# A change to a kernel

A Trainium2 kernel in Tile for eight cores. Each change is traced through the code before it is run; then its result is given, and at the end why.

## The inputs

From the reference program:

~~~python
D_MODEL = 1024
BATCH = 1
SEQ = 1024
DEPTH = 1
DEC_BATCH = 1
DEC_SEQ = 256
PAST_LEN = 128
D_PLE = 256
D_CONV = D_MODEL // 2
D_RWKV = D_MODEL // 2
HEAD_SIZE = 64
N_HEADS = D_RWKV // HEAD_SIZE
LORA_W = 64
LORA_A = 64
LORA_G = 128
D_FF = 11 * D_MODEL // 4
NORM_EPS = 1e-6
GN_EPS = HEAD_SIZE * 1e-5
IN_SIZES = (D_CONV, D_CONV, D_CONV, D_RWKV, D_RWKV, D_RWKV,
            LORA_W + LORA_A, LORA_W + LORA_A, LORA_G, D_MODEL, D_MODEL)
IN_COLS = sum(IN_SIZES)
kernel_name = 'hybrid_bidir_conv_rwkv7_encoder'
_drawn_inputs = setup_float32
def setup_float32(seed: int = 0) -> dict:
    key = jax.random.key(0)
    ks = iter(jax.random.split(key, 48))
    L = DEPTH
    def nrm(shape, scale):
        return scale * jax.random.normal(next(ks), shape, jnp.float32)
    def gain(shape):
        return 1.0 + nrm(shape, 0.05)
    return {
        'x_prompt': nrm((BATCH, SEQ, D_MODEL), 1.0),
        'x_sample': nrm((DEC_BATCH, DEC_SEQ, D_MODEL), 1.0),
        'p_prompt': nrm((DEPTH, BATCH, SEQ, D_PLE), 1.0),
        'p_sample': nrm((DEPTH, DEC_BATCH, DEC_SEQ, D_PLE), 1.0),
        'norm_mix_pre': gain((L, D_MODEL)),
        'norm_mix_post': gain((L, D_MODEL)),
        'norm_ffn_pre': gain((L, D_MODEL)),
        'norm_ffn_post': gain((L, D_MODEL)),
        'norm_ple_post': gain((L, D_MODEL)),
        'w_in': nrm((L, D_MODEL, IN_COLS), D_MODEL ** -0.5),
        'conv_w': nrm((L, 3, D_CONV), 3 ** -0.5),
        'conv_b': nrm((L, D_CONV), 0.02),
        'w_branch_a': nrm((L, D_CONV, D_MODEL), D_CONV ** -0.5),
        'shift_mu': jax.random.uniform(next(ks), (L, 2, LORA_W + LORA_A), jnp.float32, 0.2, 0.8),
        'decay_w0': -3.0 + nrm((L, 2, D_RWKV), 1.5),
        'decay_w2': nrm((L, 2, LORA_W, D_RWKV), 0.1),
        'iclr_a0': nrm((L, 2, D_RWKV), 0.5),
        'iclr_a2': nrm((L, 2, LORA_A, D_RWKV), LORA_A ** -0.5),
        'gate_g2': nrm((L, LORA_G, D_RWKV), LORA_G ** -0.5),
        'k_k': 0.85 + nrm((L, D_RWKV), 0.05),
        'k_a': 1.0 + nrm((L, D_RWKV), 0.05),
        'r_k': nrm((L, N_HEADS, HEAD_SIZE), 0.1),
        'gn_w': gain((L, D_RWKV)),
        'gn_b': nrm((L, D_RWKV), 0.02),
        'w_branch_b': nrm((L, D_RWKV, D_MODEL), D_RWKV ** -0.5),
        'w_out': nrm((L, D_MODEL, D_MODEL), D_MODEL ** -0.5),
        'w_up': nrm((L, D_MODEL, 2 * D_FF), D_MODEL ** -0.5),
        'ffn_conv_w': nrm((L, 3, 2 * D_FF), 3 ** -0.5),
        'ffn_conv_b': nrm((L, 2 * D_FF), 0.02),
        'w_down': nrm((L, D_FF, D_MODEL), D_FF ** -0.5),
        'w_ple': nrm((L, D_PLE, D_MODEL), D_PLE ** -0.5),
        'w_ple_gate': nrm((L, D_MODEL, D_MODEL), D_MODEL ** -0.5),
    }
def setup_float32(seed=0):
    import zlib
    import numpy as np
    out = dict(_drawn_inputs(seed))
    spreads = {}
    factors = {'conv_b': 4.466,
     'decay_w2': 3.699,
     'k_k': 3.633,
     'k_a': 3.395,
     'gn_w': 3.322,
     'gn_b': 8.0,
     'ffn_conv_b': 3.845}
    for name, (base, spread) in spreads.items():
        noise = np.random.default_rng([zlib.crc32(name.encode()), seed]).standard_normal(out[name].shape)
        drawn = base * np.exp(spread * noise) if base else spread * noise
        out[name] = __import__('jax').numpy.asarray(drawn.astype(out[name].dtype))
    for name, factor in factors.items():
        out[name] = (out[name] * factor).astype(out[name].dtype)
    return out
def setup_inputs():
    return {k: jnp.asarray(v).astype(jnp.bfloat16) for k, v in setup_float32(0).items()}
~~~

## The kernel

This version passes the check below. Parts that the changes do not touch are left out, as marked.

~~~python
import contextlib
import math
import ml_dtypes
import numpy as np
import concourse.bass as bass
from concourse import mybir
BF = mybir.dt.bfloat16
F32 = mybir.dt.float32
I32 = mybir.dt.int32
ACT = mybir.ActivationFunctionType
ALU = mybir.AluOpType
AX = mybir.AxisListType
P = 128
KO = 8
CDEC = math.exp(-0.5)
UW = 1288
NL = 166
LH = 168
NF = 164
def input_shard_spec():
    h8 = ("core_a", "core_b", "hbm")
    return {
# ... lines 23 to 41 left out
    def put(name, a):
        nonlocal off
        a = np.asarray(a, dtype=np.float32).reshape(128, -1)
        cols[name] = (off, off + a.shape[1])
        parts.append(a)
        off += a.shape[1]
# ... lines 48 to 71 left out
def _mask_table():
    m = np.ones((8, 40, 1), dtype=np.float32)
    m[0, 0:2] = 0
    m[7, 2:4] = 0
    m[0, 4:6] = 0
    m[7, 38:40] = 0
    return m.reshape(8 * 40, 1).astype(ml_dtypes.bfloat16)
def kernel(tc, ins, outs):
    nc = tc.nc
    V, S, G, T, SY = nc.vector, nc.scalar, nc.gpsimd, nc.tensor, nc.sync
# ... lines 82 to 84 left out
    CW = ctab.shape[1]
    pid_s = nc.sync.partition_id()
    RG = [list(range(8))]
    def preload(name):
        tc.keep_in_program_order(S.preload_act_table_set(name))
    def tt(eng, out, a, b, op):
        return eng.tensor_tensor(out, a, b, op)
    def rsqrt_newton(pool, out, x, shape, tag, iters=2):
        y = pool.tile(shape, F32, name=f"nwy_{tag}", tag=f"nwy{shape[-1]}", bufs=2)
        t = pool.tile(shape, F32, name=f"nwt_{tag}", tag=f"nwt{shape[-1]}", bufs=2)
        V.tensor_scalar(y[:].bitcast(I32), x.bitcast(I32), 1, None, ALU.logical_shift_right)
        V.tensor_scalar(y[:].bitcast(I32), y[:].bitcast(I32), -1.0, float(0x5F3759DF), ALU.mult, ALU.add)
        for it in range(iters):
            V.scalar_tensor_tensor(t[:], x, -0.5, y[:], ALU.mult, ALU.mult)
            tt(V, t[:], t[:], y[:], ALU.mult)
            dst = out if it == iters - 1 else y[:]
            V.scalar_tensor_tensor(dst, t[:], 1.5, y[:], ALU.add, ALU.mult)
# ... lines 102 to 106 left out
    ):
        cyc = [0]
        def psw(shape, dt=F32):
            return psp.tile(shape, dt, name="psw", tag="w", bufs=5)
        def psd(shape, dt=F32):
            return psp.tile(shape, dt, name="psd", tag="d", bufs=3)
        def psx(shape, dt=F32):
            cyc[0] += 1
            return psw(shape, dt) if cyc[0] % 8 < 5 else psd(shape, dt)
        ct = pp.tile([P, CW], BF, name="ct")
        def cc(name):
            a, b = ccol[name]
            return ct[:, a:b]
        ident = cc("ident")
        u_own = pp.tile([P, KO, LH], BF, name="u_own")
        yb = pp.tile([P, 4, NL], BF, name="yb", tag="yb")
        tg = pp.tile([P, 16, NL], BF, name="tg")
        ma = pp.tile([P, KO, NL], BF, name="ma")
        xe = pp.tile([P, KO, LH], BF, name="xe")
        xo = xe[:, :, 1:167]
        pT = pp.tile([P, 2, NF], BF, name="pT")
        vec = pp.tile([P, 58], F32, name="vec")
        fcv = pp.tile([P, 4, 44], F32, name="fcv")
        send = pp.tile([P, 8, NL], BF, name="send")
        recv = pp.tile([P, 8, NL], BF, name="recv")
        bcon = pp.tile([P, 4], F32, name="bcon")
        V.memset(bcon[:, 0:1], 1e-6)
        G.memset(send[:], 0.0)
        WB = 5
        wq = []
        def wblk(src3, parts=P, pool=None, tag="wblk", bufs=WB, after=None):
            t = (pool or wp).tile([P, 4096], BF, name="wblk", tag=tag, bufs=bufs)
            a, b = src3.shape[1], src3.shape[2]
            if after is not None:
                S.copy(t[0:1, 0:1], after)
            v = t[0:parts, 0:a * b].rearrange("p (a b) -> p a b", a=a)
            nc.sync.dma_start(out=v, in_=src3)
            return v
        w_in = ins["w_in"][0]
        def win_cols(c0, n):
            return w_in[:, c0:c0 + n].rearrange("(ko ki) n -> ki ko n", ki=P)
        kp_cm = tc.sbuf_pool(name="wkv", bufs=1, side="left")
# ... lines 149 to 151 left out
        if True:
            uT = kp.tile([P, KO, 1280], BF, name="uT", tag="U20")
            xab = kp.tile([P, 2, 1024], BF, name="xab", tag="X0")
            xa, xb = xab[:, 0, :], xab[0:40, 1, :]
            mk = ka.tile([40, 1], BF, name="mk")
# ... lines 157 to 165 left out
            v1 = ka.tile([64, P], BF, name="v1")
            nc.scalar.dma_start(out=v1[0:8, :], in_=ins["norm_mix_pre"][0].rearrange("(r c) -> r c", c=P))
            nc.scalar.dma_start(out=v1[56:58, :], in_=ins["shift_mu"][0])
            wA = kp.tile([P, KO, 576], BF, name="wA", tag="W10")
# ... lines 170 to 172 left out
            xs = kp.tile([P, 10, 1024], BF, name="xs", tag="B20")
# ... lines 174 to 186 left out
            hb = kp.tile([P, 5, 64], BF, name="hb")
# ... lines 188 to 190 left out
            wl2 = ka.tile([P, 2, P], BF, name="wl2")
            brow = ka.tile([P, 2, 2, 64], BF, name="brow")
# ... lines 193 to 198 left out
            g2 = ka.tile([P, 64], BF, name="g2")
            nc.sync.dma_start(out=g2[:], in_=ins["gate_g2"][0])
            v2 = ka.tile([44, 4, P], BF, name="v2")
# ... lines 202 to 207 left out
            xgs = kp.tile([P, 2, KO, LH], BF, name="xgs", tag="X1")
# ... lines 209 to 226 left out
            omu = kp.tile([P, 2], F32, name="omu")
# ... lines 228 to 232 left out
            rso = ka.tile([P, LH], F32, name="rso")
            S.activation(rso[:], ps[:], ACT.Ln, bias=bcon[:, 0:1], scale=1.0 / 1024)
            S.activation(rso[:], rso[:], ACT.Exp, scale=-0.5)
            zn = ka.tile([P, 3, LH], F32, name="zn", tag="th", bufs=2)
            tt(V, zn[:], zps[:], rso[:].unsqueeze(1).to_broadcast([P, 3, LH]), ALU.mult)
            zs = ka.tile([P, 3, NF], BF, name="zs")
            zq = ka.tile([P, 2, NF], F32, name="zq", tag="th", bufs=2)
# ... lines 240 to 246 left out
            zr = ka.tile([P, 8, 3, NF], BF, name="zr")
            with tc.collective(replica_groups=RG, shared_outs=[zr[:]], sems=1) as cx:
                (zsem,) = cx.sems
                inc = cx.remote_dma_broadcast_einops(zr[:].rearrange("p r a f -> p r (a f)"), zs[:].rearrange("p a f -> p (a f)"), remote_sem=zsem, repeat="R p f -> S p R f")
                cx.wait_inc(zsem, inc, acquire=[zr[:]], expected_ns=4500)
            wAs = wA
            for ko in range(KO):
                V.tensor_scalar(wA[:, ko, 0:192], wA[:, ko, 0:192], vec[:, ko:ko + 1], None, ALU.mult)
            ss = kp.tile([P, 10], F32, name="ss")
            rs = kp.tile([P, 10], F32, name="rs")
            rkv = kp.tile([P, 10, 3, 64], BF, name="rkv")
# ... lines 258 to 260 left out
            sig = ka.tile([P, 10, 2, 2, 64], BF, name="sig")
            kkr = ka.tile([P, 10, 64], BF, name="kkr")
            kka = ka.tile([P, 10, 64], BF, name="kka")
            k1 = ka.tile([P, 10, 64], BF, name="k1")
            sq = ka.tile([P, 10, 64], F32, name="sq", tag="sq")
            bv = kp.tile([P, 10, 64], BF, name="bv")
            s10 = ka.tile([P, 10], F32, name="s10")
            rk10 = ka.tile([P, 10], F32, name="rk10")
            b10 = kp.tile([P, 10], F32, name="b10")
            nb = ka.tile([P, 10, 2, 64], BF, name="nb")
            kd = ka.tile([P, 10, 2, 64], BF, name="kd")
            nkk = ka.tile([P, 10, 64], BF, name="nkk")
            asig = sig[:, :, :, 1, :]
            eR = kp.tile([P, 4, 10, 2, 64], BF, name="eR", tag="Z")
            PQKR = ka.tile([P, 4, 10, 2, 64], BF, name="PQKR")
            Q2 = kp.tile([P, 10, 2, 64], BF, name="Q2")
            K2 = kp.tile([P, 10, 2, 64], BF, name="K2")
            X = [kp.tile([P, 2, 10, P], BF, name=f"X{q}", tag=f"X{q}") for q in range(2)]
            TT = kp.tile([P, 10, 4, P], BF, name="TT", tag="W10")
            GM = kp.tile([P, 2, 10, 4, P], BF, name="GM", tag="B20")
            def hbc(q, a, b):
                return hb[:, q, :].unsqueeze(1).to_broadcast([P, b - a, 64])
            def p_rkv(i2s):
                pss = []
                for i2 in i2s:
                    for i in (2 * i2, 2 * i2 + 1):
                        junk = ka.tile([P, 1024], BF, name="junk", tag="junk", bufs=1)
# ... lines 288 to 299 left out
                ms2 = ka.tile([P, b - a], F32, name="ms2", tag="ms2", bufs=2)
# ... lines 301 to 304 left out
            def zl(i, d):
                if i < 8:
                    return zr[:, i, d, 0:128]
                return zsm[:, d, 4 * (i - 8):4 * (i - 7), :].rearrange("p a b -> p (a b)")
            def p_lora(i2s):
                for i2 in i2s:
                    ps = psw([P, 2, 2, 128])
                    for h in range(2):
                        for d in range(2):
                            T.matmul(ps[:, h, d, :], zl(2 * i2 + h, d), wl2[:, d, :], start=True, stop=False)
                            T.matmul(ps[:, h, d, :], cc("ones"), brow[:, d, :, :].rearrange("p a b -> p (a b)"), start=False, stop=True)
                    th = ka.tile([P, 512], F32, name="th", tag="th", bufs=2)
                    S.activation(th[:], ps[:].rearrange("p a b c -> p (a b c)"), ACT.Tanh, scale=0.5)
                    V.tensor_scalar(sig[:, 2 * i2:2 * i2 + 2].rearrange("p i d a n -> p (i d a n)"),
                                    th[:], 0.5, 0.5, ALU.mult, ALU.add)
            def p_kk(a, b):
                n = b - a
                kr = kkr[:, a:b, :]
                tt(V, kr, k_[:, a:b], hbc(0, a, b), ALU.mult)
                tt(V, sq[:, a:b, :], kr, kr, ALU.mult)
                V.tensor_reduce(s10[:, a:b], sq[:, a:b, :], AX.X, ALU.add)
                V.tensor_scalar(s10[:, a:b], s10[:, a:b], 1e-24, None, ALU.max)
                rsqrt_newton(ka, rk10[:, a:b], s10[:, a:b], [P, n], f"kk{a}", iters=3)
                tt(V, kr, kr, rk10[:, a:b].unsqueeze(2).to_broadcast([P, n, 64]), ALU.mult)
                V.tensor_scalar(nkk[:, a:b, :], kr, -1.0, None, ALU.mult)
                tt(V, kka[:, a:b, :], k_[:, a:b], hbc(1, a, b), ALU.mult)
                tt(V, k1[:, a:b, :], k_[:, a:b], kka[:, a:b, :], ALU.subtract)
            def p_dec(a, b):
                for i0 in range(a, b, 4):
                    n = min(4, b - i0)
                    for q, (nm, sc) in enumerate((("tri_i", -CDEC), ("tri_x", -CDEC), ("tri_s", -CDEC))):
                        ps = psw([P, 4, 2, 64])
                        for d in range(2):
                            T.matmul(ps[:, 0:n, d, :], cc(nm + str(d)), sig[:, i0:i0 + n, d, 0, :], start=True, stop=True)
                        dst = eR[:, q, i0:i0 + n].rearrange("p i d n -> p (i d n)")
                        srcp = ps[:, 0:n].rearrange("p i d n -> p (i d n)")
                        S.activation(dst, srcp, ACT.Exp, scale=sc)
                        if q == 0:
                            S.activation(eR[:, 3, i0:i0 + n].rearrange("p i d n -> p (i d n)"), srcp, ACT.Exp, scale=CDEC)
            def p_prod(a, b):
                for d in range(2):
                    tt(V, nb[:, a:b, d, :], nkk[:, a:b], asig[:, a:b, d, :], ALU.mult)
                    tt(V, PQKR[:, 0, a:b, d, :], nb[:, a:b, d, :], eR[:, 3, a:b, d, :], ALU.mult)
                    tt(V, kd[:, a:b, d, :], kka[:, a:b], asig[:, a:b, d, :], ALU.mult)
                    tt(V, kd[:, a:b, d, :], kd[:, a:b, d, :], k1[:, a:b], ALU.add)
                    tt(V, PQKR[:, 1, a:b, d, :], kd[:, a:b, d, :], eR[:, 3, a:b, d, :], ALU.mult)
                    tt(V, PQKR[:, 2, a:b, d, :], kkr[:, a:b], eR[:, 1, a:b, d, :], ALU.mult)
                    tt(V, PQKR[:, 3, a:b, d, :], r_[:, a:b], eR[:, 0, a:b, d, :], ALU.mult)
            def p_tt(a, b):
                for c2 in range(a // 2, b // 2):
                    pt = psw([P, 2, 4, P], BF)
                    for h in range(2):
                        for q in range(4):
                            T.transpose(pt[:, h, q, :], PQKR[:, q, 2 * c2 + h].rearrange("p d n -> p (d n)"), ident)
                    S.copy(TT[:, 2 * c2:2 * c2 + 2], pt[:])
# ... lines 360 to 372 left out
            zsm = ka.tile([P, 3, 8, 32], BF, name="zsm")
# ... lines 374 to 401 left out
            pa_ = ka.tile([P, 256], BF, name="pa_")
            pb_ = ka.tile([32, 256], BF, name="pb_")
# ... lines 404 to 415 left out
            def f_conv(j):
# ... lines 417 to 420 left out
                hs = kp.tile([P, LH], F32, name="hs", tag="hs", bufs=2)
                cv = kp.tile([P, LH], F32, name="cv", tag="cv", bufs=2)
                tm = kp.tile([P, NL], F32, name="tm", tag="tm", bufs=2)
# ... lines 424 to 429 left out
            def f_gate(o0):
                while len(wg) < 4 and len(wg) * 4 < o0 + 3:
                    wg.append(wblk(win_cols(3456 + 512 * len(wg), 512), after=zs[0:1, 2, 0:1] if len(wg) < 2 else None))
                no = min(3, 16 - o0)
                ps = psd([P, 3, NL])
                for o in range(o0, o0 + no):
                    for ko in range(KO):
                        T.matmul(ps[:, o - o0, :], wg[o // 4][:, ko, 128 * (o % 4):128 * (o % 4) + 128], u_own[:, ko, 1:167], start=ko == 0, stop=ko == KO - 1)
                S.activation(tg[:, o0:o0 + no, :], ps[:, 0:no, :], ACT.Tanh, scale=0.5)
            def f_ba(o0):
                if not wa:
                    wa.append(wblk(ins["w_branch_a"][0].rearrange("(ko ki) n -> ki ko n", ki=P)))
                no = min(3, 8 - o0)
                ps = psd([P, 3, NL])
                for o in range(o0, o0 + no):
                    for ko in range(4):
                        T.matmul(ps[:, o - o0, :], wa[0][:, ko, 128 * o:128 * o + 128], yb[:, ko, :], start=ko == 0, stop=ko == 3)
                V.scalar_tensor_tensor(ma[:, o0:o0 + no, :], tg[:, o0:o0 + no, :], 1.0, ps[:, 0:no, :], ALU.add, ALU.mult)
            fills = [lambda j=j: f_conv(j) for j in range(4)] + [lambda o=o: f_gate(o) for o in range(0, 16, 3)] + [lambda o=o: f_ba(o) for o in range(0, 8, 3)]
            def fill():
                if fills:
                    fills.pop(0)()
# ... lines 452 to 460 left out
            gt = kp.tile([P, 10, 64], BF, name="gt")
# ... lines 462 to 466 left out
            rk = ka.tile([P, 10, 64], BF, name="rk", tag="junk", bufs=1)
            rkf = ka.tile([P, 10, 64], F32, name="rkf", tag="sq")
# ... lines 469 to 475 left out
            wmd = kp.tile([P, 10, 2], F32, name="wmd")
            ps = psd([P, 10, 2])
            def step_of(c, d):
                if d == 0:
                    return c
                return 7 - c if c < 8 else 17 - c
# ... lines 482 to 485 left out
            AA = kp.tile([P, 4, 2, 10, P], BF, name="AA", tag="U20")
# ... lines 487 to 502 left out
            ka_cm.__exit__(None, None, None)
            wup = ctx.enter_context(tc.sbuf_pool(name="wup", bufs=1, side="right", reuse_waits="tile"))
            for j in range(7):
                Xi, Xo = X[j % 2], X[(j + 1) % 2]
                Ai, Ao = Ab[j % 2], Ab[(j + 1) % 2]
                ATo = ATb[j % 2]
                def AT(d, c):
                    return GM[:, d, c, 0, :] if j == 0 else ATb[(j + 1) % 2][:, d, c, :]
# ... lines 511 to 532 left out
            XF = X[1]
            zpo = kp.tile([P, 5, 640], F32, name="zpo", tag="Z")
# ... lines 535 to 539 left out
            G.memset(Mbd[:], 0.0)
            tt(G, dg[:], cc("id64").unsqueeze(1).to_broadcast([P, 10, 64]), wmd[:, :, 1:2].to_broadcast([P, 10, 64]), ALU.mult)
            for a, b in ((0, 8), (8, 10)):
                ps = psw([P, 8, 64])
                pn = psw([P, 8, 64])
                for d in range(2):
                    pd = slice(64 * d, 64 * d + 64)
                    for c in range(a, b):
                        j = step_of(c, d) - a
# ... lines 549 to 552 left out
                m = b - a - 1
                tt(V, Nw[:, a:b - 1, :], pn[:, 0:m, :], wmd[:, a + 1:b, 0:1].to_broadcast([P, m, 64]), ALU.mult)
            Sst = kp.tile([P, 10, 64], BF, name="Sst")
            Sall = kp.tile([P, 10, 64], BF, name="Sall")
            G.memset(Sall[:], 0.0)
            preload("natural_log_exp_and_others")
            for a, b in ((0, 8), (8, 10)):
                for j in range(a, b - 1):
                    if j == a:
                        V.tensor_copy(Sst[:, j + 1, :], Nw[:, j, :])
                    else:
                        ps = psw([P, 64])
                        T.matmul(ps[:], Mbd[:, j, :], Sst[:, j, :], start=True, stop=True)
                        V.scalar_tensor_tensor(Sst[:, j + 1, :], ps[:], wmd[:, j + 1, 0:1], Nw[:, j, :], ALU.mult, ALU.add)
                    cb = a + b - 1 - (j + 1)
                    G.tensor_copy(Sall[0:64, j + 1, :], Sst[0:64, j + 1, :])
                    G.tensor_copy(Sall[64:128, cb, :], Sst[64:128, j + 1, :])
            for c0, n in ((8, 2), (0, 4), (4, 4)):
                ps = psw([P, 4, P])
                for d in range(2):
                    for c in range(c0, c0 + n):
                        T.matmul(ps[64 * d:64 * d + 64, c - c0, :], XF[:, d, c, 0:64], GM[:, d, c, 1, :], start=True, stop=True)
                tt(V, Re[:, c0:c0 + n, :], ps[:, 0:n, :], TT[:, c0:c0 + n, 3, :], ALU.add)
            yoall = kp.tile([P, 30, 64], BF, name="yoall", tag="X0")
            for a, b in ((8, 10), (0, 8)):
                n = b - a
                ps = psw([P, 8, 64])
                for c in range(a, b):
                    o = ps[:, c - a, :]
                    T.matmul(o, GM[:, 0, c, 3, :], v_[:, c, :], start=c == a, stop=False)
                    T.matmul(o, GM[:, 1, c, 3, :], v_[:, c, :], start=False, stop=False)
                    T.matmul(o, GM[:, 0, c, 1, :], XF[:, 0, c, 64:128], start=False, stop=False)
# ... lines 585 to 587 left out
                mu = kp.tile([P, 8], F32, name="mu", tag="mu", bufs=2)
                m2 = kp.tile([P, 8], F32, name="m2", tag="m2", bufs=2)
                va = kp.tile([P, 8], F32, name="va", tag="va", bufs=2)
                rv = kp.tile([P, 8], F32, name="rv", tag="rv", bufs=2)
# ... lines 592 to 628 left out
        wo = [wblk(ins["w_out"][0][:, 512 * q:512 * q + 512].rearrange("(ko ki) n -> ki ko n", ki=P)) for q in range(2)]
        wu = []
        for q in range(5):
            t = wup.tile([P, 2, KO, 256], BF, name="wu", tag="wu", bufs=5)
# ... lines 633 to 636 left out
        with tc.collective(replica_groups=RG, shared_outs=[recv[:]], sems=1) as cx:
            (rsem,) = cx.sems
            inc = cx.remote_dma_broadcast_einops(recv[:], send[:], remote_sem=rsem, rearrange="R p S f -> S p R f")
            cx.wait_inc(rsem, inc, acquire=[recv[:]], expected_ns=3000)
        with tc.sbuf_pool(name="post", bufs=1, side="left", reuse_waits="tile") as fp:
            mg = fp.tile([P, KO, NL], BF, name="mg")
            recv2 = pp.tile([P, 4, NL], BF, name="recv2", tag="yb")
# ... lines 644 to 646 left out
            for q in range(5, 11):
                if q < 9:
                    if q % 2:
                        t2 = fp.tile([P, 2, 2, KO, 256], BF, name="wu2", tag="big", bufs=2)
# ... lines 651 to 653 left out
                else:
                    t = wup.tile([P, 2, KO, 256], BF, name="wu", tag="wu", bufs=5)
# ... lines 656 to 659 left out
            for o0 in range(0, 8, 3):
                no = min(3, 8 - o0)
                ps = psx([P, 3, NL])
                for o in range(o0, o0 + no):
                    for h in range(4):
                        T.matmul(ps[:, o - o0, :], wbv[:, h, 128 * o:128 * o + 128], recv2[:, h, :], start=h == 0, stop=h == 3)
                V.scalar_tensor_tensor(mg[:, o0:o0 + no, :], tg[:, 8 + o0:8 + o0 + no, :], 1.0, ps[:, 0:no, :], ALU.add, ALU.mult)
                tt(V, mg[:, o0:o0 + no, :], mg[:, o0:o0 + no, :], ma[:, o0:o0 + no, :], ALU.add)
            def colsum_rstd(sqt, n, name):
                ps = psx([P, n])
                for ko in range(KO):
                    T.matmul(ps[:], cc("ones"), sqt[:, ko, :], start=ko == 0, stop=ko == KO - 1)
                rr = fp.tile([P, n], F32, name="rr_" + name, tag="rr", bufs=2)
                S.activation(rr[:], ps[:], ACT.Ln, bias=bcon[:, 0:1], scale=1.0 / 1024)
                S.activation(rr[:], rr[:], ACT.Exp, scale=-0.5)
                return rr
            def proj_norm_res(wfun, rhsf, nk, n, scale, gcol, res, out, name):
                sqt = fp.tile([P, KO, n], BF, name="sq_" + name, tag="sqt", bufs=2)
                mgt = fp.tile([P, KO, n], F32, name="mgt_" + name, tag="mgt", bufs=1)
                for o0 in range(0, 8, 3):
                    no = min(3, 8 - o0)
                    ps = psx([P, 3, n])
                    for o in range(o0, o0 + no):
                        for k in range(nk):
                            T.matmul(ps[:, o - o0, :], wfun(k, o), rhsf(k), start=k == 0, stop=k == nk - 1)
                    S.activation(sqt[:, o0:o0 + no, :], ps[:, 0:no, :], ACT.Square, scale=scale)
                    for o in range(o0, o0 + no):
                        V.tensor_scalar(mgt[:, o, :], ps[:, o - o0, :], vec[:, gcol + o:gcol + o + 1], scale, ALU.mult, ALU.mult)
                rr = colsum_rstd(sqt, n, name)
                for h in range(2):
                    hs_ = slice(4 * h, 4 * h + 4)
                    tt(V, mgt[:, hs_, :], mgt[:, hs_, :], rr[:].unsqueeze(1).to_broadcast([P, 4, n]), ALU.mult)
                    tt(V, out[:, hs_, :], mgt[:, hs_, :], res[:, hs_, :], ALU.add)
            x1 = fp.tile([P, KO, NL], F32, name="x1")
            proj_norm_res(lambda k, o: wo[o // 4][:, k, 128 * (o % 4):128 * (o % 4) + 128], lambda k: mg[:, k, :], KO, NL, 0.5, 8, xo, x1, "mix")
            sq2 = fp.tile([P, KO, NL], BF, name="sq2", tag="sqt", bufs=2)
            for h in range(2):
                S.activation(sq2[:, 4 * h:4 * h + 4, :], x1[:, 4 * h:4 * h + 4, :], ACT.Square)
            rr2 = colsum_rstd(sq2, NL, "ffn")
            u2 = fp.tile([P, KO, NL], BF, name="u2")
            for ko in range(KO):
                V.scalar_tensor_tensor(u2[:, ko, :], x1[:, ko, :], vec[:, 16 + ko:17 + ko], rr2[:], ALU.mult, ALU.mult)
            preload("gelu_apprx_tanh_and_others")
            hid = fp.tile([P, 22, NF], BF, name="hid")
# ... lines 704 to 708 left out
            for j in range(22):
# ... lines 710 to 714 left out
                for g in range(2):
                    cj = 22 * g + j
                    t = fp.tile([P, NF], F32, name=f"h{g}", tag=f"h{g}", bufs=3)
# ... lines 718 to 721 left out
                ge = fp.tile([P, NF], F32, name="ge", tag="ge", bufs=3)
                S.activation(ge[:], hh[0][:], ACT.Gelu_apprx_tanh)
                tt(G, hid[:, j, :], ge[:], hh[1][:], ALU.mult)
            preload("natural_log_exp_and_others")
            x2 = fp.tile([P, KO, NF], F32, name="x2")
            proj_norm_res(lambda k, o: wd[k // 4][:, k % 4, 128 * o:128 * o + 128], lambda k: hid[:, k, :], 22, NF, 1.0, 24, x1[:, :, 1:165], x2, "dn")
            wpg = [wblk(ins["w_ple_gate"][0][:, 512 * q:512 * q + 512].rearrange("(ko ki) n -> ki ko n", ki=P)) for q in range(2)]
            wpl = wblk(ins["w_ple"][0].rearrange("(ko ki) n -> ki ko n", ki=P))
            preload("exp_and_others")
            x2b = fp.tile([P, KO, NF], BF, name="x2b")
            for h in range(2):
                S.copy(x2b[:, 4 * h:4 * h + 4, :], x2[:, 4 * h:4 * h + 4, :])
            pw = fp.tile([P, KO, NF], BF, name="pw")
            for o0 in range(0, 8, 3):
                no = min(3, 8 - o0)
                ps = psx([P, 3, NF])
                for o in range(o0, o0 + no):
                    for k in range(2):
                        T.matmul(ps[:, o - o0, :], wpl[:, k, 128 * o:128 * o + 128], pT[:, k, :], start=k == 0, stop=k == 1)
                S.mul(pw[:, o0:o0 + no, :], ps[:, 0:no, :], 0.5)
            tq = fp.tile([P, KO, NF], F32, name="tq", tag="mgt", bufs=1)
            sq3 = fp.tile([P, KO, NF], BF, name="sq3", tag="sqt", bufs=2)
            for o0 in range(0, 8, 3):
                no = min(3, 8 - o0)
                ps = psx([P, 3, NF])
                for o in range(o0, o0 + no):
                    for k in range(KO):
                        T.matmul(ps[:, o - o0, :], wpg[o // 4][:, k, 128 * (o % 4):128 * (o % 4) + 128], x2b[:, k, :], start=k == 0, stop=k == KO - 1)
                S.activation(tq[:, o0:o0 + no, :], ps[:, 0:no, :], ACT.Tanh, scale=0.5)
                V.scalar_tensor_tensor(tq[:, o0:o0 + no, :], tq[:, o0:o0 + no, :], 1.0, pw[:, o0:o0 + no, :], ALU.add, ALU.mult)
                S.activation(sq3[:, o0:o0 + no, :], tq[:, o0:o0 + no, :], ACT.Square)
            preload("natural_log_exp_and_others")
            rr3 = colsum_rstd(sq3, NF, "ple")
            x3 = fp.tile([P, KO, NF], BF, name="x3")
            for ko in range(KO):
                V.scalar_tensor_tensor(tq[:, ko, :], tq[:, ko, :], vec[:, 32 + ko:33 + ko], rr3[:], ALU.mult, ALU.mult)
            for h in range(2):
                tt(V, x3[:, 4 * h:4 * h + 4, :], tq[:, 4 * h:4 * h + 4, :], x2[:, 4 * h:4 * h + 4, :], ALU.add)
            fin = fp.tile([P, 1024], BF, name="fin")
            fins = fp.tile([32, 1024], BF, name="fins")
            pt = psx([P, KO, P], BF)
            pt2 = psx([32, KO, P], BF)
            for ko in range(KO):
                T.transpose(pt[:, ko, :], x3[:, ko, 0:128], ident)
                T.transpose(pt2[:, ko, :], x3[:, ko, 132:164], ident)
            S.copy(fin[:], pt[:].rearrange("p a b -> p (a b)"))
            V.tensor_copy(fins[:], pt2[:].rearrange("p a b -> p (a b)"))
            ev = fp.tile([P, 8, 1024], BF, name="ev", tag="big", bufs=2)
            evs = fp.tile([32, 8, 1024], BF, name="evs", tag="big", bufs=2)
            with tc.collective(replica_groups=RG, shared_outs=[ev[:], evs[:]], sems=2) as cx:
                s1, s2 = cx.sems
                i1 = cx.remote_dma_broadcast_einops(ev[:], fin[:], remote_sem=s1, repeat="R p f -> S p R f")
                i2 = cx.remote_dma_broadcast_einops(evs[:], fins[:], remote_sem=s2, repeat="R p f -> S p R f")
                cx.wait_inc(s1, i1, acquire=[ev[:]])
                cx.wait_inc(s2, i2, acquire=[evs[:]])
            nc.sync.dma_start(out=outs[0][0].rearrange("(r p) f -> p r f", p=P), in_=ev[:])
            nc.scalar.dma_start(out=outs[1][0].rearrange("(r p) f -> p r f", p=32), in_=evs[:])
~~~

## The check

Each version is built for the chip and then run in the instruction-level simulator with its race detector on. The run must end, and the outputs must be finite and agree with the reference within bounds. A version can fail by a data race, a semaphore race, a deadlock, NaN or inf, wrong values, a read of memory that it has not written, or a refusal by the build. The simulator fills memory that was never written with NaN and refuses most reads of bytes that still belong to an earlier tile. Tile gives a tile its slot at its first write; tiles of one tag take their slots in the order in which the code first writes them, while other ready work may be reordered; a deadlock over slots is found when the kernel is built. The race detector takes semaphore waits and drains, with what follows from them, as order. Queue order serves between TensorE's matmuls and transposes, except in the row-tile case below; on another engine it does not order a compute instruction's write after an earlier compute instruction's read, whatever the distance. It also counts as data races, when nothing orders them, two engines on one PSUM bank and 32-partition quadrant, reads included; two matmuls from different row tiles of one tiling mode into one bank and quadrant; and two Pool instructions in which different Q7 cores both read or both write the same 16 partitions, the cores being counted from each operand's start partition. A wait on an engine's compute instruction covers its earlier compute instructions. Most reads of SBUF or PSUM bytes last written under another tensor's name are refused, padding included.

## Change 1, to the kernel above

~~~diff
--- before.py
+++ after.py
@@ -4,6 +4,7 @@
 import numpy as np
 import concourse.bass as bass
 from concourse import mybir
+from concourse.replica_groups import CoreAddress, get_dma_mask_from_physical, logical_to_physical_core_id
 BF = mybir.dt.bfloat16
 F32 = mybir.dt.float32
 I32 = mybir.dt.int32
@@ -539,7 +540,7 @@
             y2a = zpo[:, 4, :].rearrange("p (j k) -> p j k", k=64)
             G.memset(Mbd[:], 0.0)
             tt(G, dg[:], cc("id64").unsqueeze(1).to_broadcast([P, 10, 64]), wmd[:, :, 1:2].to_broadcast([P, 10, 64]), ALU.mult)
-            for a, b in ((0, 8), (8, 10)):
+            def p_mn(a, b):
                 ps = psw([P, 8, 64])
                 pn = psw([P, 8, 64])
                 for d in range(2):
@@ -556,7 +557,7 @@
             Sall = kp.tile([P, 10, 64], BF, name="Sall")
             G.memset(Sall[:], 0.0)
             preload("natural_log_exp_and_others")
-            for a, b in ((0, 8), (8, 10)):
+            def p_scan(a, b):
                 for j in range(a, b - 1):
                     if j == a:
                         V.tensor_copy(Sst[:, j + 1, :], Nw[:, j, :])
@@ -565,16 +566,25 @@
                         T.matmul(ps[:], Mbd[:, j, :], Sst[:, j, :], start=True, stop=True)
                         V.scalar_tensor_tensor(Sst[:, j + 1, :], ps[:], wmd[:, j + 1, 0:1], Nw[:, j, :], ALU.mult, ALU.add)
                     cb = a + b - 1 - (j + 1)
-                    G.tensor_copy(Sall[0:64, j + 1, :], Sst[0:64, j + 1, :])
+                    S.copy(Sall[0:64, j + 1, :], Sst[0:64, j + 1, :])
                     G.tensor_copy(Sall[64:128, cb, :], Sst[64:128, j + 1, :])
-            for c0, n in ((8, 2), (0, 4), (4, 4)):
-                ps = psw([P, 4, P])
-                for d in range(2):
-                    for c in range(c0, c0 + n):
-                        T.matmul(ps[64 * d:64 * d + 64, c - c0, :], XF[:, d, c, 0:64], GM[:, d, c, 1, :], start=True, stop=True)
-                tt(V, Re[:, c0:c0 + n, :], ps[:, 0:n, :], TT[:, c0:c0 + n, 3, :], ALU.add)
+            def p_re(c0, n):
+                ps = psd([P, 4, P])
+                for c in range(c0, c0 + n):
+                    T.matmul(ps[:, c - c0, :], ident, TT[:, c, 3, :], start=c == c0, stop=False)
+                    for d in range(2):
+                        T.matmul(ps[64 * d:64 * d + 64, c - c0, :], XF[:, d, c, 0:64], GM[:, d, c, 1, :], start=False, stop=c == c0 + n - 1)
+                S.copy(Re[:, c0:c0 + n, :], ps[:, 0:n, :])
+            p_mn(0, 8)
+            p_scan(0, 8)
+            p_re(0, 4)
+            p_re(4, 4)
             yoall = kp.tile([P, 30, 64], BF, name="yoall", tag="X0")
-            for a, b in ((8, 10), (0, 8)):
+            for a, b in ((0, 8), (8, 10)):
+                if a == 8:
+                    p_mn(8, 10)
+                    p_scan(8, 10)
+                    p_re(8, 2)
                 n = b - a
                 ps = psw([P, 8, 64])
                 for c in range(a, b):
@@ -665,38 +675,52 @@
                         T.matmul(ps[:, o - o0, :], wbv[:, h, 128 * o:128 * o + 128], recv2[:, h, :], start=h == 0, stop=h == 3)
                 V.scalar_tensor_tensor(mg[:, o0:o0 + no, :], tg[:, 8 + o0:8 + o0 + no, :], 1.0, ps[:, 0:no, :], ALU.add, ALU.mult)
                 tt(V, mg[:, o0:o0 + no, :], mg[:, o0:o0 + no, :], ma[:, o0:o0 + no, :], ALU.add)
-            def colsum_rstd(sqt, n, name):
-                ps = psx([P, n])
-                for ko in range(KO):
-                    T.matmul(ps[:], cc("ones"), sqt[:, ko, :], start=ko == 0, stop=ko == KO - 1)
-                rr = fp.tile([P, n], F32, name="rr_" + name, tag="rr", bufs=2)
-                S.activation(rr[:], ps[:], ACT.Ln, bias=bcon[:, 0:1], scale=1.0 / 1024)
-                S.activation(rr[:], rr[:], ACT.Exp, scale=-0.5)
-                return rr
-            def proj_norm_res(wfun, rhsf, nk, n, scale, gcol, res, out, name):
-                sqt = fp.tile([P, KO, n], BF, name="sq_" + name, tag="sqt", bufs=2)
-                mgt = fp.tile([P, KO, n], F32, name="mgt_" + name, tag="mgt", bufs=1)
-                for o0 in range(0, 8, 3):
-                    no = min(3, 8 - o0)
-                    ps = psx([P, 3, n])
-                    for o in range(o0, o0 + no):
-                        for k in range(nk):
-                            T.matmul(ps[:, o - o0, :], wfun(k, o), rhsf(k), start=k == 0, stop=k == nk - 1)
-                    S.activation(sqt[:, o0:o0 + no, :], ps[:, 0:no, :], ACT.Square, scale=scale)
-                    for o in range(o0, o0 + no):
-                        V.tensor_scalar(mgt[:, o, :], ps[:, o - o0, :], vec[:, gcol + o:gcol + o + 1], scale, ALU.mult, ALU.mult)
-                rr = colsum_rstd(sqt, n, name)
-                for h in range(2):
-                    hs_ = slice(4 * h, 4 * h + 4)
-                    tt(V, mgt[:, hs_, :], mgt[:, hs_, :], rr[:].unsqueeze(1).to_broadcast([P, 4, n]), ALU.mult)
-                    tt(V, out[:, hs_, :], mgt[:, hs_, :], res[:, hs_, :], ALU.add)
+            def expn(out, in_, scale=1.0 / 1024):
+                S.activation(out, in_, ACT.Ln, bias=bcon[0:out.shape[0], 0:1], scale=scale)
+                S.activation(out, out, ACT.Exp, scale=-0.5)
             x1 = fp.tile([P, KO, NL], F32, name="x1")
-            proj_norm_res(lambda k, o: wo[o // 4][:, k, 128 * (o % 4):128 * (o % 4) + 128], lambda k: mg[:, k, :], KO, NL, 0.5, 8, xo, x1, "mix")
-            sq2 = fp.tile([P, KO, NL], BF, name="sq2", tag="sqt", bufs=2)
+            mm = fp.tile([P, KO, NL], F32, name="mm")
+            sqs = fp.tile([P, 3, KO, NL], BF, name="sqs")
+            sxx = fp.tile([P, NL], F32, name="sxx")
+            u2 = fp.tile([P, KO, NL], BF, name="u2")
+            sqx = u2
             for h in range(2):
-                S.activation(sq2[:, 4 * h:4 * h + 4, :], x1[:, 4 * h:4 * h + 4, :], ACT.Square)
-            rr2 = colsum_rstd(sq2, NL, "ffn")
-            u2 = fp.tile([P, KO, NL], BF, name="u2")
+                S.activation(sqx[:, 4 * h:4 * h + 4, :], xo[:, 4 * h:4 * h + 4, :], ACT.Square)
+            ps = psx([P, NL])
+            for ko in range(KO):
+                T.matmul(ps[:], cc("ones"), sqx[:, ko, :], start=ko == 0, stop=ko == KO - 1)
+            S.copy(sxx[:], ps[:])
+            sums = psx([P, 3, NL])
+            for o0 in range(0, 8, 3):
+                no = min(3, 8 - o0)
+                osl = slice(o0, o0 + no)
+                ps = psx([P, 3, NL])
+                for o in range(o0, o0 + no):
+                    for k in range(KO):
+                        T.matmul(ps[:, o - o0, :], wo[o // 4][:, k, 128 * (o % 4):128 * (o % 4) + 128], mg[:, k, :], start=k == 0, stop=k == KO - 1)
+                S.activation(sqs[:, 0, osl, :], ps[:, 0:no, :], ACT.Square, scale=0.5)
+                for o in range(o0, o0 + no):
+                    V.tensor_scalar(mm[:, o, :], ps[:, o - o0, :], vec[:, 8 + o:9 + o], 0.5, ALU.mult, ALU.mult)
+                S.activation(sqs[:, 2, osl, :], mm[:, osl, :], ACT.Square)
+                tt(V, sqs[:, 1, osl, :], mm[:, osl, :], xo[:, osl, :], ALU.mult)
+                for o in range(o0, o0 + no):
+                    for q in (0, 2, 1):
+                        T.matmul(sums[:, q, :], cc("ones"), sqs[:, q, o, :], start=o == 0 and q == 0, stop=o == KO - 1 and q == 1)
+            rr = fp.tile([P, NL], F32, name="rr")
+            rr2 = fp.tile([P, NL], F32, name="rr2")
+            t2 = fp.tile([P, NL], F32, name="t2")
+            expn(rr[:], sums[:, 0, :])
+            tt(V, t2[:], sums[:, 2, :], rr[:], ALU.mult)
+            V.scalar_tensor_tensor(t2[:], sums[:, 1, :], 2.0, t2[:], ALU.mult, ALU.add)
+            tt(V, t2[:], t2[:], rr[:], ALU.mult)
+            V.scalar_tensor_tensor(t2[:], t2[:], 1.0, sxx[:], ALU.mult, ALU.add)
+            V.tensor_scalar(t2[:], t2[:], 0.0, None, ALU.max)
+            expn(rr2[:], t2[:])
+            for q in range(4):
+                e = V if q < 3 else G
+                ksl = slice(2 * q, 2 * q + 2)
+                tt(e, mm[:, ksl, :], mm[:, ksl, :], rr[:].unsqueeze(1).to_broadcast([P, 2, NL]), ALU.mult)
+                tt(e, x1[:, ksl, :], mm[:, ksl, :], xo[:, ksl, :], ALU.add)
             for ko in range(KO):
                 V.scalar_tensor_tensor(u2[:, ko, :], x1[:, ko, :], vec[:, 16 + ko:17 + ko], rr2[:], ALU.mult, ALU.mult)
             preload("gelu_apprx_tanh_and_others")
@@ -723,56 +747,100 @@
                 S.activation(ge[:], hh[0][:], ACT.Gelu_apprx_tanh)
                 tt(G, hid[:, j, :], ge[:], hh[1][:], ALU.mult)
             preload("natural_log_exp_and_others")
-            x2 = fp.tile([P, KO, NF], F32, name="x2")
-            proj_norm_res(lambda k, o: wd[k // 4][:, k % 4, 128 * o:128 * o + 128], lambda k: hid[:, k, :], 22, NF, 1.0, 24, x1[:, :, 1:165], x2, "dn")
-            wpg = [wblk(ins["w_ple_gate"][0][:, 512 * q:512 * q + 512].rearrange("(ko ki) n -> ki ko n", ki=P)) for q in range(2)]
-            wpl = wblk(ins["w_ple"][0].rearrange("(ko ki) n -> ki ko n", ki=P))
+            wpl = wblk(ins["w_ple"][0].rearrange("(ko ki) n -> ki ko n", ki=P), pool=wup, tag="wu", bufs=5)
+            wpg = [wblk(ins["w_ple_gate"][0][:, 512 * q:512 * q + 512].rearrange("(ko ki) n -> ki ko n", ki=P), pool=wup, tag="wu", bufs=5) for q in range(2)]
+            pw = fp.tile([P, KO, NF], BF, name="pw")
+            ofs = ((0, 3), (3, 3), (6, 2))
+            sqf = sqs[:, 0, :, 0:NF]
+            mf = mm[:, :, 0:NF]
+            sums2 = psd([P, NF])
+            for o0, no in ofs:
+                osl = slice(o0, o0 + no)
+                ps = psw([P, 3, NF])
+                for o in range(o0, o0 + no):
+                    for k in range(22):
+                        T.matmul(ps[:, o - o0, :], wd[k // 4][:, k % 4, 128 * o:128 * o + 128], hid[:, k, :], start=k == 0, stop=k == 21)
+                S.activation(sqf[:, osl, :], ps[:, 0:no, :], ACT.Square)
+                for o in range(o0, o0 + no):
+                    V.tensor_scalar(mf[:, o, :], ps[:, o - o0, :], vec[:, 24 + o:25 + o], None, ALU.mult)
+                    T.matmul(sums2[:], cc("ones"), sqf[:, o, :], start=o == 0, stop=o == KO - 1)
+            expn(rr[:, 0:NF], sums2[:])
             preload("exp_and_others")
             x2b = fp.tile([P, KO, NF], BF, name="x2b")
-            for h in range(2):
-                S.copy(x2b[:, 4 * h:4 * h + 4, :], x2[:, 4 * h:4 * h + 4, :])
-            pw = fp.tile([P, KO, NF], BF, name="pw")
-            for o0 in range(0, 8, 3):
-                no = min(3, 8 - o0)
-                ps = psx([P, 3, NF])
+            for q in range(4):
+                ksl = slice(2 * q, 2 * q + 2)
+                tt(V, mf[:, ksl, :], mf[:, ksl, :], rr[:, 0:NF].unsqueeze(1).to_broadcast([P, 2, NF]), ALU.mult)
+                tt(V, x2b[:, ksl, :], mf[:, ksl, :], x1[:, ksl, 1:165], ALU.add)
+            for o0, no in ofs:
+                ps = psw([P, 3, NF])
                 for o in range(o0, o0 + no):
                     for k in range(2):
                         T.matmul(ps[:, o - o0, :], wpl[:, k, 128 * o:128 * o + 128], pT[:, k, :], start=k == 0, stop=k == 1)
                 S.mul(pw[:, o0:o0 + no, :], ps[:, 0:no, :], 0.5)
-            tq = fp.tile([P, KO, NF], F32, name="tq", tag="mgt", bufs=1)
-            sq3 = fp.tile([P, KO, NF], BF, name="sq3", tag="sqt", bufs=2)
-            for o0 in range(0, 8, 3):
-                no = min(3, 8 - o0)
-                ps = psx([P, 3, NF])
-                for o in range(o0, o0 + no):
-                    for k in range(KO):
-                        T.matmul(ps[:, o - o0, :], wpg[o // 4][:, k, 128 * (o % 4):128 * (o % 4) + 128], x2b[:, k, :], start=k == 0, stop=k == KO - 1)
-                S.activation(tq[:, o0:o0 + no, :], ps[:, 0:no, :], ACT.Tanh, scale=0.5)
-                V.scalar_tensor_tensor(tq[:, o0:o0 + no, :], tq[:, o0:o0 + no, :], 1.0, pw[:, o0:o0 + no, :], ALU.add, ALU.mult)
-                S.activation(sq3[:, o0:o0 + no, :], tq[:, o0:o0 + no, :], ACT.Square)
+            tq = fp.tile([P, KO, NF], BF, name="tq")
+            tg_ = fp.tile([P, KO, NF], BF, name="tg_")
+            sq3 = sqs[:, 2, :, 0:NF]
+            gps = [psw([P, 3, NF]) for _ in ofs]
+            for k in range(KO):
+                for gi, (o0, no) in enumerate(ofs):
+                    for o in range(o0, o0 + no):
+                        T.matmul(gps[gi][:, o - o0, :], wpg[o // 4][:, k, 128 * (o % 4):128 * (o % 4) + 128], x2b[:, k, :], start=k == 0 and o == o0, stop=k == KO - 1 and o == o0 + no - 1)
+            x2T = fp.tile([P, 1024], BF, name="x2T")
+            x2Ts = fp.tile([32, 1024], BF, name="x2Ts")
+            pt = psd([P, KO, P], BF)
+            pt2 = psd([32, KO, P], BF)
+            for ko in range(KO):
+                T.transpose(pt[:, ko, :], x2b[:, ko, 0:128], ident)
+                T.transpose(pt2[:, ko, :], x2b[:, ko, 132:164], ident)
+            V.tensor_copy(x2T[:], pt[:].rearrange("p a b -> p (a b)"))
+            V.tensor_copy(x2Ts[:], pt2[:].rearrange("p a b -> p (a b)"))
+            pq = psw([P, KO, P], BF)
+            pq2 = psw([32, KO, P], BF)
+            pc = psd([P, 2])
+            pc2 = psd([32, 2])
+            for gi, (o0, no) in enumerate(ofs):
+                osl = slice(o0, o0 + no)
+                S.activation(tq[:, osl, :], gps[gi][:, 0:no, :], ACT.Tanh, scale=0.5)
+                V.scalar_tensor_tensor(tq[:, osl, :], tq[:, osl, :], 1.0, pw[:, osl, :], ALU.add, ALU.mult)
+                S.activation(sq3[:, osl, :], tq[:, osl, :], ACT.Square)
+                for o in range(o0, o0 + no):
+                    V.tensor_scalar(tg_[:, o, :], tq[:, o, :], vec[:, 32 + o:33 + o], None, ALU.mult)
+                    T.transpose(pq[:, o, :], tg_[:, o, 0:128], ident)
+                    T.transpose(pq2[:, o, :], tg_[:, o, 132:164], ident)
+                    T.matmul(pc[:, 0:1], sq3[:, o, 0:128], cc("ones")[:, 0:1], start=o == 0, stop=o == KO - 1)
+                    T.matmul(pc2[:, 0:1], sq3[:, o, 132:164], cc("ones")[:, 0:1], start=o == 0, stop=o == KO - 1)
             preload("natural_log_exp_and_others")
-            rr3 = colsum_rstd(sq3, NF, "ple")
-            x3 = fp.tile([P, KO, NF], BF, name="x3")
-            for ko in range(KO):
-                V.scalar_tensor_tensor(tq[:, ko, :], tq[:, ko, :], vec[:, 32 + ko:33 + ko], rr3[:], ALU.mult, ALU.mult)
-            for h in range(2):
-                tt(V, x3[:, 4 * h:4 * h + 4, :], tq[:, 4 * h:4 * h + 4, :], x2[:, 4 * h:4 * h + 4, :], ALU.add)
+            r3 = fp.tile([P, 1], F32, name="r3")
+            r3s = fp.tile([32, 1], F32, name="r3s")
+            expn(r3[:], pc[:, 0:1])
+            expn(r3s[:], pc2[:, 0:1])
             fin = fp.tile([P, 1024], BF, name="fin")
             fins = fp.tile([32, 1024], BF, name="fins")
-            pt = psx([P, KO, P], BF)
-            pt2 = psx([32, KO, P], BF)
-            for ko in range(KO):
-                T.transpose(pt[:, ko, :], x3[:, ko, 0:128], ident)
-                T.transpose(pt2[:, ko, :], x3[:, ko, 132:164], ident)
-            S.copy(fin[:], pt[:].rearrange("p a b -> p (a b)"))
-            V.tensor_copy(fins[:], pt2[:].rearrange("p a b -> p (a b)"))
+            V.scalar_tensor_tensor(fin[:], pq[:].rearrange("p a b -> p (a b)"), r3[:, 0:1], x2T[:], ALU.mult, ALU.add)
+            S.activation(fins[:], pq2[:].rearrange("p a b -> p (a b)"), ACT.Copy, scale=r3s[:, 0:1])
+            tt(V, fins[:], fins[:], x2Ts[:], ALU.add)
             ev = fp.tile([P, 8, 1024], BF, name="ev", tag="big", bufs=2)
             evs = fp.tile([32, 8, 1024], BF, name="evs", tag="big", bufs=2)
             with tc.collective(replica_groups=RG, shared_outs=[ev[:], evs[:]], sems=2) as cx:
                 s1, s2 = cx.sems
-                i1 = cx.remote_dma_broadcast_einops(ev[:], fin[:], remote_sem=s1, repeat="R p f -> S p R f")
-                i2 = cx.remote_dma_broadcast_einops(evs[:], fins[:], remote_sem=s2, repeat="R p f -> S p R f")
-                cx.wait_inc(s1, i1, acquire=[ev[:]])
-                cx.wait_inc(s2, i2, acquire=[evs[:]])
-            nc.sync.dma_start(out=outs[0][0].rearrange("(r p) f -> p r f", p=P), in_=ev[:])
-            nc.scalar.dma_start(out=outs[1][0].rearrange("(r p) f -> p r f", p=32), in_=evs[:])
+                for arm in tc.SwitchCoreId([mybir.EngineType.Pool]):
+                    node = int(arm) // 128
+                    rank = arm.logical % 8
+                    base = arm.logical - rank
+                    phys = [logical_to_physical_core_id(base + r, node) for r in range(8)]
+                    if rank == 0:
+                        cx.wait_entry_barrier(synchronizes=[])
+                        n = sum(get_dma_mask_from_physical(phys[r], phys[0]).bit_count() for r in range(1, 8))
+                        cx.wait_inc(s1, n, acquire=[ev[:]])
+                        cx.wait_inc(s2, n, acquire=[evs[:]])
+                    else:
+                        dst = CoreAddress.from_physical(phys[0])
+                        kw = dict(pid=dst.pnc, routing_id=dst.rid, dma_engine_mask=get_dma_mask_from_physical(phys[rank], phys[0]))
+                        cx.remote_dma(ev[:, rank, :], fin[:], remote_sem=s1, **kw)
+                        cx.remote_dma(evs[:, rank, :], fins[:], remote_sem=s2, **kw)
+            o0v = outs[0][0].rearrange("(r p) f -> p r f", p=P)
+            o1v = outs[1][0].rearrange("(r p) f -> p r f", p=32)
+            nc.sync.dma_start(out=o0v[:, 0, :], in_=fin[:])
+            nc.scalar.dma_start(out=o1v[:, 0, :], in_=fins[:])
+            nc.sync.dma_start(out=o0v[:, 1:8, :], in_=ev[:, 1:8, :])
+            nc.scalar.dma_start(out=o1v[:, 1:8, :], in_=evs[:, 1:8, :])
~~~

### Trace

1. Hunks, in the diff's order.
- Import of `CoreAddress`, `get_dma_mask_from_physical`, `logical_to_physical_core_id`.
- The `Mbd`/`Nw` and scan loops become `p_mn`, `p_scan`. One `Sall` copy moves to ScalarE.
- `p_re` uses tag "d", adds TT by an identity matmul, and evacuates on ScalarE. Chunks 0–7 now run before 8–9.
- The mix norm uses `mm`, `sqs`, `sxx`, `rr`, `rr2`, `t2` and a three-row bank `sums`.
- The down projection uses `sums2`, with `mf`, `sqf` as views. `wpl`, `wpg` move to tag "wu".
- The PLE tail uses `gps` (three w banks), `pt`/`pt2`, `pq`/`pq2`, `pc`/`pc2`, `r3`/`r3s`.
- The last exchange becomes a gather to rank 0 inside `SwitchCoreId`. Four output DMAs replace two.

2. `p_re(0, 4)`: the tile is 4 x 128 fp32 = 2048 bytes, one bank. At c=0 the identity matmul has `start=c == c0`, so it clears the bank's bits in all four quadrants and writes columns 0–127. The d=0 and d=1 matmuls add on partitions 0–63 and 64–127. At c=1 the identity matmul has start False; columns 128–255 have clear bits, so it overwrites. c=3 does the same on 384–511. The Trainium skill's PSUM page states this rule (one `first_mm`, disjoint columns). All contractions span 128 rows, so there is one row tile. The sum closes correctly.

3. Does the new chunk order read a state not yet made? The (0, 8) pass needs `Sall` columns 0–7. `p_scan(0, 8)` writes j+1 = 1..7 below and cb = 6..0 above. `G.memset(Sall[:], 0.0)` supplies the rest. `p_mn(8, 10)`, `p_scan(8, 10)` and `p_re(8, 2)` run before the second pass. `S.copy(Sall[0:64...` has SBUF operands, legal on ScalarE. The definitions of `Mbd`, `dg`, `Nw`, `Re` and part of the y loop are left out, so possible aliasing there stays open.

4. Mix norm. `sums` holds 3 x 166 x 4 = 1992 bytes, within a bank. The only start is o=0, q=0; q=2 and q=1 then find clear bits. At o=3 all three rows accumulate; at o=7, q=1 comes last. Row 0 is the raw sum of squares, row 1 the sum of mm·x, row 2 the sum of mm². The code forms `sums[2]*rr`, adds `2*sums[1]`, multiplies by `rr`, and adds `sxx`: exactly the sum of (x + mm·rr)². Each VectorE instruction has one PSUM tensor. `sqx = u2` is read by the `sxx` matmuls before the later `u2` write; this is one tile, so the anti-dependence is tracked. The GpSimd share (q=3) touches only `mm`, `rr`, `x1`, `xo`, all SBUF.

5. Could slots block? While `sums` is held, each projection `ps` is read by ScalarE and VectorE and freed, so no cycle appears. In the tail, tag w holds `gps` x 3, then `pq`, `pq2`: five of five. The earlier `pw` tiles are freed by `S.mul`. Tag d goes `sums2`, `pt`, `pt2`, `pc`, `pc2`. `pc` follows the `expn` that frees `sums2`; `pc2` follows `V.tensor_copy(x2T...)`. Neither release depends on `pc` or `pc2`. Closed.

6. Weights: `wpl` and two `wpg` take "wu" slots, 4096 bf16 = 8 KiB, the same size as `wu`. They come after the whole FFN loop in the text, so the earlier `wu` readers can retire. `wpl` fills 2048 elements and only those are read. The SBUF total cannot be formed from the printed lines.

7. Tail arithmetic. Each `gps` bank has one start at k=0, o=o0; the other columns begin on clear bits, and k=7 completes them. `pc[:, 0:1]` sums `sq3` over features with tokens on partitions, so `r3` is a per-token scalar. `fin` is `pq*r3 + x2T`: one PSUM input, one SBUF tensor, one SBUF scalar. The transposes have even runs of 128 in their own banks. Using bf16 `x2b` as the residual adds one rounding. `ACT.Copy` takes a per-partition scale pointer; ScalarE pointer scales are described by the Trainium skill's ScalarE page, while the builder's treatment for Copy is not shown.

8. The gather: who writes `ev` on each core? For rank 3, the arm executes only `cx.remote_dma(ev[:, rank, :], fin[:], remote_sem=s1, **kw)` with `dst = CoreAddress.from_physical(phys[0])`. That writes plane 3 of core 0's `ev`. Ranks 1, 2 and 7 do the same with planes 1, 2 and 7. So core 0 receives planes 1–7, and waits through `cx.wait_inc(s1, n, acquire=[ev[:]])` with n summed over the seven masks. Plane 0 is never written, and core 0's outputs for it come from `fin`. Core 0 is consistent, provided each DMA increments once per mask bit; that line is not visible.

9. Which cores read `ev`? After the collective, outside the switch, every core executes `nc.sync.dma_start(out=o0v[:, 1:8, :], in_=ev[:, 1:8, :])` and the matching `evs` store. On core 3, no DMA targets its `ev`: all destinations are `phys[0]`. Nor does its arm wait on s1 or s2. The removed code used `remote_dma_broadcast_einops`, which filled `ev` on every core, with a wait on every core.

10. What are those bytes on core 3? `ev` has tag "big", bufs 2. It is 8 x 1024 x 2 = 16384 bytes; `wu2` is 2 x 2 x 8 x 256 x 2 = 16384 bytes. q=5 and q=7 created two `wu2` tiles, filling both slots. `ev` and `evs` reuse them. So on cores 1–7 the stores read bytes last written as `wu2`, under another name. No line there writes `ev` first. Might the `acquire=[ev[:]]` close it? It sits in the rank 0 arm, so at run time it moves no bytes into other cores. The check refuses such a read.

11. Could the output of cores 1–7 be irrelevant? Possibly only core 0's output is compared; the output placement is not printed. That would excuse the values, not the refused read. Whether a collective's shared output counts as claimed on every core is builder behaviour not shown, and is the main doubt.

12. Weighing. The PSUM groups, slot order and norm algebra close. The certain flaw on every schedule is the read of `ev[:, 1:8, :]` and `evs[:, 1:8, :]` on the seven cores that receive nothing. It should be met at the output stores, as a read of bytes still belonging to `wu2`. The forecast is a stale or unwritten read; a pass remains possible if the collective marks its shared outputs on all cores and only core 0 is compared.

Verdict before the run: it reads memory that it has not written, or goes out of bounds (chance of passing: 33 in 100).

### Result

The version read memory that it had not written, or went out of bounds.

~~~text
concourse.bass_interp.WorkerFailure: Worker process crashed during simulation: 4 (exit code 1), 7 (exit code 1)
Worker 4 raised RuntimeError: Attempt to read data for sbuf tensor ev_3479 (id: 241) accessed memory that's potentially conflicting with
- wu2_2240 (line 660, id: 143)
(The other workers' errors are in this exception's `raised`, and on stderr.)
~~~

## Trying a fix

Steps 9 and 10 found it: `ev_3479` on worker 4 reads the slot of `wu2_2240` (line 660), since that core receives nothing. A repair must give `ev` and `evs` written bytes on every core before the collective; on Pool, its arms and join follow.

~~~diff
--- before.py
+++ after.py
@@ -822,4 +822,6 @@
             ev = fp.tile([P, 8, 1024], BF, name="ev", tag="big", bufs=2)
             evs = fp.tile([32, 8, 1024], BF, name="evs", tag="big", bufs=2)
+            G.memset(ev[:], 0.0)
+            G.memset(evs[:], 0.0)
             with tc.collective(replica_groups=RG, shared_outs=[ev[:], evs[:]], sems=2) as cx:
                 s1, s2 = cx.sems
~~~

Both tiles take their slots on all cores after the last `wu2` readers, so planes 1 to 7 hold zeros wherever no DMA lands. Core 0 still receives its seven planes. The risks are the order of its memsets before the peers' writes, which rests on the collective's entry, the mask-bit count `n`, and outputs of cores 1 to 7 being compared; the last would defeat the gather itself. No space is added. Chance of passing: 56 in 100.

The patched version passed the check.

The run, in the simulator and not on a chip, confirms that local writes of `ev` and `evs` suffice; neither memset was tested alone. The patch only quiets the check: ranks 1–7 still store seven planes without results, now zeros. Stores run only for rank 0 would be another place to mend; no run tried it. The try's "A repair must give `ev` and `evs` written bytes on every core" is therefore too strict: without those reads, ranks 1–7 need no written bytes there.

## Why change 1 failed

The deciding rule is the check's: most reads of SBUF or PSUM bytes last written under another tensor's name are refused, and the reads by these stores are among them. Before the change, `remote_dma_broadcast_einops` wrote both tiles on every core. `acquire=[ev[:]]` only declares a count that later accesses wait for; neither it nor padding at the join writes a byte. On a chip (not run) the failing version's stores would carry stale bytes into those planes; likely only the checker objects.

The trace in hindsight. Steps 9 and 10 decided it, with the right cause. Step 8 is false in "the arm executes only `cx.remote_dma(ev[:, rank, :]...`": each arm of ranks 1–7 issues two sends, the second being `evs[:, rank, :]` with s2. Step 4 is false in "Each VectorE instruction has one PSUM tensor": `tt(V, t2[:], t2[:], rr[:], ALU.mult)` has none, and at most one holds.

The message settles step 11's main doubt: listing `ev` in `shared_outs` does not count as writing it on every core. The patched version's pass indicates that the check does not need those seven planes from ranks 1–7, and that n balances in the simulator. Step 3 left aliasing open on left-out lines, and step 6 the SBUF total; both pass there. No second fault was named.

To carry over. When a broadcast becomes a gather to one core, check each later read of the receive buffer that still runs on all cores: on the cores that receive nothing, either the bytes were written there under that name, or the read must not run. A fill makes the bytes readable, but it does not make them results.
